# A change to a kernel

A Trainium2 kernel in Tile for eight cores. Each change is traced through the code before it is run; then its result is given, and at the end why.

## The inputs

From the reference program:

~~~python
D_MODEL = 1024
BATCH = 1
SEQ = 1024
DEPTH = 2
GRID_W = 64
CTX_LEN = 256
Q_BLOCK = 128
ROPE_THETA = 10000.0
EPS = 1e-6
GQA_HEADS = 16
GQA_KV_HEADS = 4
GQA_HEAD_DIM = D_MODEL // GQA_HEADS
GQA_GROUP = GQA_HEADS // GQA_KV_HEADS
MLA_HEADS = 16
MLA_NOPE_DIM = 64
MLA_ROPE_DIM = 32
MLA_V_DIM = 64
MLA_Q_RANK = 384
MLA_KV_RANK = 256
MLA_QK_DIM = MLA_NOPE_DIM + MLA_ROPE_DIM
D_FF = -(-8 * D_MODEL // (3 * 256)) * 256
N_MIXERS = 2
N_A = (DEPTH + 1) // 2
N_B = DEPTH // 2
kernel_name = "hybrid_gqa_mla_prefix_dit"
_drawn_inputs = setup_float32
def setup_float32(seed: int = 0) -> dict:
    key = jax.random.key(0)
    ks = jax.random.split(key, 24)
    def nrm(k, shape, scale):
        return jax.random.normal(k, shape, jnp.float32) * scale
    D = D_MODEL
    return {
        "x": nrm(ks[0], (BATCH, SEQ, D), 1.0),
        "c": nrm(ks[1], (BATCH, D), 1.0),
        "ctx": nrm(ks[2], (BATCH, CTX_LEN, D), 1.0),
        "c_ctx": nrm(ks[3], (D,), 1.0),
        "norm1": 1.0 + nrm(ks[4], (DEPTH, D), 0.02),
        "norm2": 1.0 + nrm(ks[5], (DEPTH, D), 0.02),
        "w_mod": nrm(ks[6], (DEPTH, D, 6 * D), 0.5 * D ** -0.5),
        "b_mod": nrm(ks[7], (DEPTH, 6 * D), 0.02),
        "w_gate_up": nrm(ks[8], (DEPTH, D, 2 * D_FF), D ** -0.5),
        "w_down": nrm(ks[9], (DEPTH, D_FF, D), D_FF ** -0.5),
        "gqa_w_qkv": nrm(ks[10], (N_A, D, (GQA_HEADS + 2 * GQA_KV_HEADS) * GQA_HEAD_DIM), D ** -0.5),
        "gqa_q_norm": 1.0 + nrm(ks[11], (N_A, GQA_HEAD_DIM), 0.02),
        "gqa_k_norm": 1.0 + nrm(ks[12], (N_A, GQA_HEAD_DIM), 0.02),
        "gqa_w_o": nrm(ks[13], (N_A, GQA_HEADS * GQA_HEAD_DIM, D), (GQA_HEADS * GQA_HEAD_DIM) ** -0.5),
        "mla_w_in": nrm(ks[14], (N_B, D, MLA_Q_RANK + MLA_KV_RANK + MLA_ROPE_DIM), D ** -0.5),
        "mla_q_a_norm": 1.0 + nrm(ks[15], (N_B, MLA_Q_RANK), 0.02),
        "mla_q_b": nrm(ks[16], (N_B, MLA_Q_RANK, MLA_HEADS * MLA_QK_DIM), MLA_Q_RANK ** -0.5),
        "mla_kv_a_norm": 1.0 + nrm(ks[17], (N_B, MLA_KV_RANK), 0.02),
        "mla_kv_b": nrm(ks[18], (N_B, MLA_KV_RANK, MLA_HEADS * (MLA_NOPE_DIM + MLA_V_DIM)), MLA_KV_RANK ** -0.5),
        "mla_w_o": nrm(ks[19], (N_B, MLA_HEADS * MLA_V_DIM, D), (MLA_HEADS * MLA_V_DIM) ** -0.5),
        "final_norm": 1.0 + nrm(ks[20], (D,), 0.02),
    }
def setup_float32(seed=0):
    import zlib
    import numpy as np
    out = dict(_drawn_inputs(seed))
    spreads = {}
    factors = {'ctx': 5.906,
     'norm1': 8.0,
     'norm2': 6.318,
     'gqa_q_norm': 8.0,
     'gqa_k_norm': 8.0,
     'mla_q_a_norm': 8.0,
     'mla_kv_a_norm': 8.0,
     'final_norm': 2.963}
    for name, (base, spread) in spreads.items():
        noise = np.random.default_rng([zlib.crc32(name.encode()), seed]).standard_normal(out[name].shape)
        drawn = base * np.exp(spread * noise) if base else spread * noise
        out[name] = __import__('jax').numpy.asarray(drawn.astype(out[name].dtype))
    for name, factor in factors.items():
        out[name] = (out[name] * factor).astype(out[name].dtype)
    return out
def setup_inputs():
    return {k: jnp.asarray(v).astype(jnp.bfloat16) for k, v in setup_float32(0).items()}
~~~

## The kernel

This version passes the check below. Parts that the changes do not touch are left out, as marked.

~~~python
from collections import deque
import numpy as np
from concourse import mybir
import concourse.bass as bass
ALL = ("core_a", "core_b", "hbm")
AF = mybir.ActivationFunctionType
OP = mybir.AluOpType
X = mybir.AxisListType.X
BF = mybir.dt.bfloat16
F16 = mybir.dt.float16
F32 = mybir.dt.float32
EPS = 1e-6
I32 = mybir.dt.int32
SU = 64.0
RS = 0.375
def input_shard_spec():
    return {
        "x": (None, ALL, None),
        "ctx": (None, ALL, None),
        "mla_q_b": (None, None, ALL),
        "mla_kv_b": (None, None, ALL),
    }
def rope_angles(rot_dim):
    n = rot_dim // 4
    inv = (10000.0 ** (-np.arange(n, dtype=np.float32) / np.float32(n))).astype(np.float32)
    row = np.repeat(np.arange(16, dtype=np.float32), 64)
    col = np.tile(np.arange(64, dtype=np.float32), 16)
    ang = np.concatenate([row[:, None] * inv, col[:, None] * inv], axis=-1).astype(np.float32)
    return np.cos(ang).astype(np.float32), np.sin(ang).astype(np.float32)
def kernel(tc, ins, outs):
    nc = tc.nc
    G = [list(range(8))]
    V, S, P, T, SP = nc.vector, nc.scalar, nc.gpsimd, nc.tensor, nc.sync
# ... lines 34 to 40 left out
    with tc.sbuf_pool(name="cst", bufs=1) as cst, tc.sbuf_pool(name="wring", bufs=9) as wring, \
            tc.sbuf_pool(name="act", bufs=1) as act, tc.sbuf_pool(name="tmp", bufs=2) as tmp, \
            tc.psum_pool(name="ps", bufs=1) as ps:
        def bank(tag, bufs, shape=(128, 512), dt=F32):
            return ps.tile(list(shape), dt, name=tag, tag=tag, bufs=bufs)
        def ps_s(shape=(128, 512), dt=F32):
            return bank("s", 2, shape, dt)
        def ps_a(shape=(128, 512), dt=F32):
            return bank("a", 3, shape, dt)
        def ps_pv(shape=(128, 512), dt=F32):
            return bank("pv", 1, shape, dt)
        def ps_m(shape=(128, 512), dt=F32):
            return bank("m", 1, shape, dt)
        mA_s = cst.tile([128, 4], F32, name="mA_s")
        mA_g = cst.tile([128, 8, 4], F32, name="mA_g")
        mB_s = cst.tile([128, 20], F32, name="mB_s")
        mB_g = cst.tile([128, 8, 20], F32, name="mB_g")
        KVF = 512 + 128 + 260 + 64
        kv_s = act.tile([128, KVF], F16, name="kv_s")
        kv_gf = act.tile([128, 8, 1024], F16, name="kv_g")
        kv_g = kv_gf[:, :, 0:KVF]
        lk_s = act.tile([128, 480], F16, name="lk_s")
        lk_gf = act.tile([128, 8, 512], F16, name="lk_g")
        lk_g = lk_gf[:, :, 0:480]
        lq_s = act.tile([128, 384], F16, name="lq_s")
        lq_gf = act.tile([128, 8, 512], F16, name="lq_g")
        lq_g = lq_gf[:, :, 0:384]
        y_s = act.tile([128, 8, 128], F16, name="y_s")
        y_g = act.tile([128, 8, 128], F16, name="y_g")
        ytok = act.tile([128, 16, 64], F16, name="ytok")
        o_s = ytok[:].rearrange("p h e -> p (h e)").bitcast(BF)
        o_g = kv_gf[:].bitcast(BF)
        r_s = act.tile([128, 162], F32, name="r_s")
# ... lines 74 to 78 left out
        ) as cc:
            def gather(slot, dst, src, repeat=None, rearrange=None):
                kw = dict(repeat=repeat) if repeat else dict(rearrange=rearrange)
                inc = cc.remote_dma_broadcast_einops(dst, src, remote_sem=cc.sems[slot], **kw)
                trig = cc.last_trigger
                cc.wait_inc(cc.sems[slot], inc, acquire=[dst])
                return trig
            def after(later, earlier):
                tc.add_manual_dep(later.ins, earlier.ins.name, mybir.DependencyInfo(mybir.DependencyClass.Sync, mybir.DependencyReason.DATA), reason="dma pacing")
            pid = nc.sync.partition_id()
            onesb = cst.tile([128, 128], BF, name="onesb")
            V.memset(onesb[:], 1.0)
            wconst = cst.tile([128, 512], BF, name="wconst")
            P.memset(wconst[:], 0.0)
            warm = cst.tile([128, 1], F32, name="warm")
# ... lines 94 to 96 left out
            vec = cst.tile([64, 128], BF, name="vec")
# ... lines 98 to 100 left out
            identf = cst.tile([128, 128], F32, name="identf")
            S.dma_start(out=identf[:], in_=identD[:, :])
            xt = ph0.tile([128, 1024], BF, name="xt")
            ct = ph0.tile([32, 1024], BF, name="ct")
            bmA = cst.tile([1, 256], BF, name="bmA")
            bmB = cst.tile([1, 1280], BF, name="bmB")
# ... lines 107 to 110 left out
            def wload(shape):
                n = int(np.prod(shape))
                if spare:
                    v = spare.pop(0)[:, 0:n]
                else:
                    v = wring.tile([128, 4096], BF, name="w", tag="w")[:, 0:n]
                if len(shape) == 2:
                    v = v.rearrange("p (a b) -> p a b", a=shape[0])
                if len(shape) == 3:
                    v = v.rearrange("p (a b c) -> p a b c", a=shape[0], b=shape[1])
                return v
            def qdma(dst, src):
                d = SP.dma_start(out=dst, in_=src)
                if len(queue) >= 3:
                    after(d, queue[-3])
                if hold[0] is not None:
                    after(d, hold[0])
                    hold[0] = None
                queue.append(d)
            def ld(src, shape, v=None):
                if v is None:
                    v = wload(shape)
                a = shape[0]
                step = max(1, a // 2) if int(np.prod(shape)) > 2048 else a
                for k in range(0, a, step):
                    e = min(a, k + step)
                    qdma(v[:, k:e], src[:, k:e])
                return v
# ... lines 139 to 148 left out
            gq = cst.tile([128, 64], BF, name="gq")
            gk = cst.tile([128, 64], BF, name="gk")
            P.dma_start(out=gq[:], in_=ins["gqa_q_norm"][:, :].partition_broadcast(128).rearrange("p a f -> p (a f)"))
            P.dma_start(out=gk[:], in_=ins["gqa_k_norm"][:, :].partition_broadcast(128).rearrange("p a f -> p (a f)"))
            tabA = cst.tile([128, 128], F32, name="tabA")
            SP.dma_start(out=tabA[:], in_=tokA[bass.ds(pid * 128, 128), :])
            tabB = cst.tile([128, 1024], F32, name="tabB")
            S.dma_start(out=tabB[64:128, :], in_=cosB[:, :])
            tabK = cst.tile([128, 128], F32, name="tabK")
# ... lines 158 to 160 left out
            identh = cst.tile([128, 128], F16, name="identh")
            identb = cst.tile([128, 128], BF, name="identb")
            V.tensor_copy(identh[:], identf[:])
            V.tensor_copy(identb[:], identf[:])
            sel4 = cst.tile([1, 4], BF, name="sel4")
# ... lines 166 to 170 left out
            ones1k = cst.tile([128, 128], BF, name="ones1k")
            V.memset(ones1k[:], 1.0 / 1024)
            ones256 = cst.tile([128, 128], BF, name="ones256")
            V.memset(ones256[:], 1.0 / 256)
            ones128 = cst.tile([128, 128], BF, name="ones128")
            V.memset(ones128[:], 1.0 / 128)
            epsl = cst.tile([1, 128], F32, name="epsl")
            V.memset(epsl[:, 0:128], EPS)
            epsm = cst.tile([2, 128], F32, name="epsm")
# ... lines 180 to 182 left out
            epsq = cst.tile([2, 162], F32, name="epsq")
# ... lines 184 to 186 left out
            epsr = cst.tile([1, 160], F32, name="epsr")
            V.memset(epsr[:], 1.0)
            def rsqrt(out, z, q=slice(0, 128)):
                sh = list(out.shape)
                a = tmp.tile([128, 162], F32, name="ra")[q, 0:sh[1]]
                b = tmp.tile([128, 162], F32, name="rb")[q, 0:sh[1]]
                V.tensor_scalar(a.bitcast(I32), z.bitcast(I32), -0.5, 1597463007.0, OP.mult, OP.add)
                V.tensor_tensor(b, a, a, OP.mult)
                V.tensor_tensor(b, b, z, OP.mult)
                V.scalar_tensor_tensor(b, b, -10.0 / 3.0, b, OP.add, OP.mult)
                V.scalar_tensor_tensor(out, b, 5.0, a, OP.add, OP.mult)
            def rsqrt_fine(out, z):
                sh = list(out.shape)
                a = tmp.tile([128, 162], F32, name="ra")[0:sh[0], 0:sh[1]]
                b = tmp.tile([128, 162], F32, name="rb")[0:sh[0], 0:sh[1]]
                V.tensor_scalar(a.bitcast(I32), z.bitcast(I32), -0.5, 1597463007.0, OP.mult, OP.add)
                for o in (a, out):
                    V.scalar_tensor_tensor(b, a, -0.5, a, OP.mult, OP.mult)
                    V.tensor_tensor(b, b, z, OP.mult)
                    V.scalar_tensor_tensor(o, b, 1.5, a, OP.add, OP.mult)
            vps = ps_m((128, 64), BF)
            T.transpose(vps[:, 0:16], vec[0:16, :], identb[0:16, 0:16])
            cT32 = cst.tile([128, 16], F32, name="cT32")
# ... lines 210 to 212 left out
            c4 = cst.tile([128, 8, 4], F16, name="c4")
# ... lines 214 to 219 left out
            vT = cst.tile([128, 64], F32, name="vT")
# ... lines 221 to 223 left out
            V.tensor_copy(vT[:, 59:61], vps2[:, 59:61])
            def gemv_mm(mp, w, b, nch):
                for c in range(nch):
                    for k in range(8):
                        T.matmul(mp[:, c, :], w[:, k, 128 * c:128 * c + 128], c4[:, k, :], start=(k == 0), stop=False)
                    T.matmul(mp[:, c, :], b[:, 128 * c:128 * c + 128], sel4[:], start=False, stop=True)
                return mp
            def gemv_ev(mp, dst, nch):
                mh = tmp.tile([128, 12], F32, name="mh")
                mv = mp[:, 0:nch].rearrange("p c (b h) -> p c b h", h=2)
                mhv = mh[:, 0:2 * nch].rearrange("p (c b) -> p c b", b=2)
                V.tensor_copy(mhv, mv[:, :, :, 0])
                V.tensor_tensor(dst.rearrange("p (c b) -> p c b", b=2), mv[:, :, :, 1], mhv, OP.add)
            gemv_ev(gemv_mm(ps_s((128, 6, 4)), wmA, bmA[:], 2), mA_s[:], 2)
            hold[0] = gather(0, mA_g[:], mA_s[:], repeat="R p f -> S p R f")
            w_q = [ld(wqkv[:, :, 512 * j:512 * j + 512], (8, 512)) for j in range(2)]
            wmB = ld(w[:, :, bass.ds(pid * 512 + 2048, 512)], (8, 512))
            w = kp(ins["w_mod"][1])
            wmC = [ld(w[:, :, bass.ds(pid * 768 + 384 * j, 384)], (8, 384)) for j in range(2)]
            SP.dma_start(out=bmB[:, 0:512], in_=ins["b_mod"][0:1, bass.ds(pid * 512 + 2048, 512)])
            SP.dma_start(out=bmB[:, 512:1280], in_=ins["b_mod"][1:2, bass.ds(pid * 768, 768)])
            def ab(sc, sh, nv, name):
                a = cst.tile([128, 2, 8], F32, name=name)
                V.tensor_scalar(a[:], sc, 1.0, RS, OP.add, OP.mult)
                V.tensor_tensor(a[:], a[:], vT[:, nv:nv + 8].unsqueeze(1).to_broadcast([128, 2, 8]), OP.mult)
                return a, sh
            def gsu(g, name):
                t = cst.tile([128, 2, 8], F32, name=name)
                V.tensor_scalar(t[:], g, SU, None, OP.mult)
                return t
            xT = act.tile([128, 8, 160], F32, name="xT")
            for h in range(2):
                tp = ps_a((128, 4, 160), BF)
                for k in range(4):
                    kk = 4 * h + k
                    T.transpose(tp[:, k, 0:128], xt[:, 128 * kk:128 * kk + 128], identb[:])
                    T.transpose(tp[:, k, 128:160], ct[:, 128 * kk:128 * kk + 128], identb[0:32, 0:32])
                (S.copy if h else V.tensor_copy)(xT[:, 4 * h:4 * h + 4, :], tp[:])
            def rstd_of(n, warm_n):
                rp = ps_m((128, 160))
                T.matmul(rp[:, 0:n], epsl[:, 0:128], epsr[:, 0:n], start=True, stop=False)
                for k in range(8):
                    sq = tmp.tile([128, 160], BF, name="sq", bufs=4)
                    S.activation(sq[:, 0:n], xT[:, k, 0:n], AF.Square)
                    T.matmul(rp[:, 0:n], ones1k[:], sq[:, 0:n], start=False, stop=(k == 7))
                if warm_n:
                    wp = ps_pv()
                    for i in range(warm_n):
                        T.matmul(wp[:], sq[:, 0:128], wconst[:], start=True, stop=True)
                r = tmp.tile([128, 160], F32, name="rstd")
                rsqrt(r[:, 0:n], rp[:, 0:n])
                return r
            hT = act.tile([128, 8, 160], F16, name="hT")
            hL = act.tile([128, 8, 160], F16, name="hL")
            def norm_mod(n, A, B, split=False, warm_n=9):
                r = rstd_of(n, warm_n)
                parts = [(0, slice(0, 128))] + ([(1, slice(128, 160))] if n == 160 else [])
                for k in range(8):
                    t = tmp.tile([128, 160], F32, name="nt", bufs=5)
                    (P if k in (2, 5) else V).tensor_tensor(t[:, 0:n], xT[:, k, 0:n], r[:, 0:n], OP.mult)
                    for b, sl in parts:
                        if split:
                            V.tensor_scalar(t[:, sl], t[:, sl], A[:, b, k:k + 1], B[:, b, k:k + 1], OP.mult, OP.add)
                        elif k in (1, 4, 7):
                            S.activation(hT[:, k, sl], t[:, sl], AF.Identity, bias=B[:, b, k:k + 1], scale=A[:, b, k:k + 1])
                        else:
                            (P if k in (2, 5) else V).tensor_scalar(hT[:, k, sl], t[:, sl], A[:, b, k:k + 1], B[:, b, k:k + 1], OP.mult, OP.add)
                    if split:
                        S.copy(hT[:, k, :], t[:])
                        P.tensor_tensor(hL[:, k, :], t[:], hT[:, k, :], OP.subtract)
            mA = mA_g[:].rearrange("p r (c b) -> p b (r c)", b=2)
            A, B = ab(mA[:, :, 8:16], mA[:, :, 0:8], 16, "A1_0")
            norm_mod(160, A, B, split=True, warm_n=0)
            kt_x = kv_s[:, 0:512].rearrange("p (g t) -> p g t", g=4)
            kt_c = kv_s[:, 512:640].rearrange("p (g t) -> p g t", g=4)
            v_x = kv_s[:, 640:900].rearrange("p (g e) -> p g e", e=65)
            vt_c = kv_s[:, 900:964].rearrange("p (j t) -> p j t", j=2)
            def rope_tab(g, name):
                ta = cst.tile([128, 128], F32, name=name)
                V.tensor_tensor(ta[:, 0:64], tabA[:, 0:64], g[:], OP.mult)
                V.tensor_tensor(ta[:, 64:96], tabA[:, 64:96], g[:, 32:64], OP.mult)
                V.tensor_tensor(ta[:, 96:128], tabA[:, 96:128], g[:, 0:32], OP.mult)
                return ta
            tq = rope_tab(gq, "tq")
            tk = rope_tab(gk, "tk")
            def run(gen):
                for _ in gen:
                    pass
            def qk_norm(p, nh, x, tab, g, lo, qd):
                src = ph0.tile([128, 8, 64], F32, name="qsrc")[:, 0:nh, :] if x else None
                sq = ph0.tile([128, 8, 64], F32, name="qsq")[:, 0:nh, :]
                t1 = ph0.tile([128, 8, 64], F32, name="qt1")[:, 0:nh, :]
                pv = p.rearrange("p (h e) -> p h e", e=64)
                S.activation(sq, pv, AF.Square, scale=0.125)
                if x:
                    S.copy(src, pv)
                yield
                ss = tmp.tile([128, 16], F32, name="qss")[:, 0:nh]
                rr = tmp.tile([128, 16], F32, name="qrr")[:, 0:nh]
                a = tmp.tile([128, 16], F32, name="qra")[:, 0:nh]
                b = tmp.tile([128, 16], F32, name="qrb")[:, 0:nh]
                V.reduce_sum(ss, sq, axis=X)
                if x:
                    bc = lambda ap, w: ap.unsqueeze(1).to_broadcast([128, nh, w])
                    t2 = ph0.tile([128, 8, 64], F32, name="qt2")[:, 0:nh, :]
                    P.tensor_tensor(t2[:, :, 0:32], src[:, :, 32:64], bc(tab[:, 64:96], 32), OP.mult)
                    P.tensor_tensor(t2[:, :, 32:64], src[:, :, 0:32], bc(tab[:, 96:128], 32), OP.mult)
                    V.tensor_tensor(t1, pv, bc(tab[:, 0:64], 64), OP.mult)
                else:
                    V.tensor_tensor(t1, pv, g[:, :].unsqueeze(1).to_broadcast([128, nh, 64]), OP.mult)
                yield
                V.tensor_scalar(ss, ss, EPS, None, OP.add)
                yield
                V.tensor_scalar(a.bitcast(I32), ss.bitcast(I32), -0.5, 1597463007.0, OP.mult, OP.add)
                yield
                for it, o in enumerate((a, rr)):
                    V.scalar_tensor_tensor(b, a, -0.5, a, OP.mult, OP.mult)
                    yield
                    V.tensor_tensor(b, b, ss, OP.mult)
                    if x and it == 0:
                        V.tensor_tensor(t1, t1, t2, OP.add)
                    yield
                    V.scalar_tensor_tensor(o, b, 1.5, a, OP.add, OP.mult)
                    yield
                rb = rr.unsqueeze(2).to_broadcast([128, nh, 64])
                if lo:
                    V.tensor_tensor(t1, t1, rb, OP.mult)
                    S.copy(qd[:, :, 0:64], t1)
                    V.tensor_tensor(qd[:, :, 64:96], t1[:, :, 0:32], qd[:, :, 0:32], OP.subtract)
                    V.tensor_tensor(qd[:, :, 97:128], t1[:, :, 32:63], qd[:, :, 32:63], OP.subtract)
                else:
                    V.tensor_tensor(qd[:, :, 0:64], t1, rb, OP.mult)
                    P.tensor_copy(qd[:, :, 64:96], qd[:, :, 0:32])
                    P.tensor_copy(qd[:, :, 97:128], qd[:, :, 32:63])
                yield
            def proj_tok(dst, sl, w, c0, c1):
                for k in range(8):
                    T.matmul(dst, hT[:, k, sl], w[:, k, c0:c1], start=(k == 0), stop=False)
                for k in range(8):
                    T.matmul(dst, hL[:, k, sl], w[:, k, c0:c1], start=False, stop=(k == 7))
            kvx = ps_s()
            proj_tok(kvx[:], slice(0, 128), w_kv, 0, 512)
            kvc = ps_s((128, 64))
            for i, h in enumerate((hT, hL)):
                for k in range(8):
                    for j in range(4):
                        T.matmul(kvc[32 * j:32 * j + 32, :], h[:, k, 128:160], w_kv[:, k, 64 * j:64 * j + 64], start=(i == 0 and k == 0), stop=(i == 1 and k == 7))
            vtc = ps_pv((128, 2, 32))
            for j in range(2):
                for k in range(8):
                    T.matmul(vtc[:, j, :], w_kv[:, k, 256 + 128 * j:384 + 128 * j], hT[:, k, 128:160], start=(k == 0), stop=(k == 7))
            kd = ph0.tile([128, 4, 128], F16, name="kd")
            kdc = ph0.tile([128, 1, 128], F16, name="kdc")
            P.memset(kd[:, :, 96:97], 1.0)
            P.memset(kdc[:, :, 96:97], 1.0)
            S.copy(v_x[:, :, 0:64], kvx[:, 256:512].rearrange("p (g e) -> p g e", e=64))
            S.copy(vt_c, vtc[:])
            gather(12, kv_g[:, :, 640:KVF], kv_s[:, 640:KVF], repeat="R p f -> S p R f")
            run(qk_norm(kvx[:, 0:256], 4, True, tk, gk, True, kd[:]))
            run(qk_norm(kvc[:], 1, False, None, gk, True, kdc[:]))
            qx0 = ps_a()
            proj_tok(qx0[:], slice(0, 128), w_q[0], 0, 512)
            ktp = ps_a((128, 5, 128), F16)
            for g in range(4):
                T.transpose(ktp[:, g, :], kd[:, g, :], identh[:])
            T.transpose(ktp[:, 4, :], kdc[:, 0, :], identh[:])
            V.tensor_copy(kv_s[:, 0:640].rearrange("p (g t) -> p g t", g=5), ktp[:])
            hold[0] = gather(2, kv_g[:, :, 0:640], kv_s[:, 0:640], repeat="R p f -> S p R f")
            qd = ph0.tile([128, 16, 128], F16, name="qd")
            qdc = ph0.tile([128, 4, 128], F16, name="qdc")
            qT = act.tile([128, 16, 128], F16, name="qT")
            qTc = act.tile([128, 4, 128], F16, name="qTc")
            P.memset(qd[:, :, 96:97], 0.0)
            P.memset(qdc[:, :, 96:97], 0.0)
            kct = act.tile([128, 4, 256], F16, name="kct")
            w_o0 = []
            def load_rows(w, nk, per):
                return [ld(kp(w)[:, k:min(nk, k + per), :], (min(nk, k + per) - k, 1024)) for k in range(0, nk, per)]
            def load_gu(i, j0=0, j1=11, h=None):
                w = kp(ins["w_gate_up"][i])
                out = []
                for j in range(j0, j1):
                    v = wload((2, 8, 256))
                    qdma(v[:, 0], w[:, :, 256 * j:256 * j + 256])
                    qdma(v[:, 1], w[:, :, 2816 + 256 * j:2816 + 256 * j + 256])
                    out.append(v)
                    if j == 0 and h is not None:
                        hold[0] = h
                return out
            w_o0 = load_rows(ins["gqa_w_o"][0], 8, 4)
            w_in = kp(ins["mla_w_in"][0])
            w_inb = cst.tile([128, 8 * 672], BF, name="w_inb")
            w_ikv = ld(w_in[:, :, 384:672], (8, 288), w_inb[:, 0:2304].rearrange("p (k f) -> p k f", k=8))
            w_iq = ld(w_in[:, :, 0:384], (8, 384), w_inb[:, 2304:5376].rearrange("p (k f) -> p k f", k=8))
            w_kvb = ld(kp(ins["mla_kv_b"][0]), (2, 256), cst.tile([128, 2, 256], BF, name="w_kvb")[:])
            w_qb = ld(kp(ins["mla_q_b"][0]), (3, 192), cst.tile([128, 3, 192], BF, name="w_qb")[:])
            M0, M1 = {}, {}
            bg = deque()
            def drain(t):
                while any(d <= t for d, _ in bg):
                    run(bg.popleft()[1])
            def tick():
                while bg:
                    try:
                        next(bg[0][1])
                        return
                    except StopIteration:
                        bg.popleft()
            LAG, N = 13, 40
            def attention(max_l, max_r, max_c, s_l, s_r, v_r, m_dst, finish, kdim, ticks):
                us, ss, pts, cur = {}, {}, {}, {}
                def umm(t):
                    g, u = t // 10, t % 10
                    h0, i = 2 * (u // 5), u % 5
                    sp = ps_a()
                    if i < 4:
                        T.matmul(sp[:], max_l(g, h0 + i // 2), max_r(g, i % 2), start=True, stop=True)
                    else:
                        for h in range(2):
                            T.matmul(sp[:, 256 * h:256 * h + 256], max_l(g, h0 + h), max_c(g), start=True, stop=True)
                    us[t] = sp
                def ured(t):
                    g, u = t // 10, t % 10
                    h0, i = 2 * (u // 5), u % 5
                    if u == 0:
                        cur["nm"] = tmp.tile([128, 4, 3], F32, name="nm", bufs=2)
                    nm, sp = cur["nm"], us.pop(t)
                    if i < 4:
                        V.reduce_max(nm[:, h0 + i // 2, i % 2:i % 2 + 1], sp[:], axis=X, negate=True)
                    else:
                        V.reduce_max(nm[:, h0:h0 + 2, 2:3], sp[:].rearrange("p (h f) -> p h f", h=2), axis=X, negate=True)
                    if u == 9:
                        cur["neg"] = tmp.tile([128, 4], F16, name="negm", bufs=2)
                        V.tensor_reduce(cur["neg"][:], nm[:], X, OP.min)
                def mset(g):
                    mp = bank("n", 1)
                    for h in range(4):
                        T.matmul(mp[96:97, 128 * h:128 * h + 128], cur["neg"][:, h:h + 1], identh[:], start=True, stop=True)
                    S.copy(m_dst(g), mp[96:97, :])
                def smm(e):
                    sp = ps_s() if e < N - 9 else ps_a()
                    T.matmul(sp[:], s_l(e // 10, e % 10), s_r(e // 10), start=True, stop=True)
                    ss[e] = sp
                def expo(e):
                    pt = tmp.tile([128, 512], F16, name="pt", bufs=4)
                    S.activation(pt[:], ss.pop(e)[:], AF.Exp, scale=kdim ** -0.5)
                    pts[e] = pt
                def pvmm(e):
                    g, kt = e // 10, e % 10
                    if kt == 0:
                        cur["pv"] = ps_pv((128, 4, 65))
                    pv, pt = cur["pv"], pts.pop(e)
                    for h in range(4):
                        T.matmul(pv[:, h, :], pt[:, 128 * h:128 * h + 128], v_r(g, kt), start=(kt == 0 and h == 0), stop=(kt == 9), skip_group_check=True)
                    if kt == 9:
                        rc = tmp.tile([128, 4], F32, name="rc", bufs=2)
                        V.reciprocal(rc[:], pv[:, :, 64])
                        finish(g, pv, rc)
                umm(0)
                for t in range(N + LAG + 2):
# ... lines 484 to 486 left out
                    if t < N:
                        ured(t)
                    if t % 10 == 1 and 1 <= t // 10 <= 4:
                        mset(t // 10 - 1)
                    e = t - LAG
# ... lines 492 to 497 left out
                    for _ in range(ticks(t)):
                        tick()
                while bg:
                    run(bg.popleft()[1])
            vc1 = act.tile([128, 2, 4, 65], F16, name="vc1")
            P.memset(vc1[:, :, :, 64:65], 1.0)
            vtg = act.tile([128, 2, 256], F16, name="vtg")
            yT = act.tile([128, 8, 160], F16, name="yT")
            def s_l0(g, kt):
                if kt < 8:
                    return kv_g[:, kt, 128 * g:128 * g + 128]
                return kct[:, g, 128 * (kt - 8):128 * (kt - 8) + 128]
            def v_r0(g, kt):
                if kt < 8:
                    return kv_g[:, kt, 640 + 65 * g:705 + 65 * g]
                return vc1[:, kt - 8, g, :]
            def q_turn(j, bank):
                for g in (2 * j, 2 * j + 1):
                    tp = bank((128, 4, 128), F16)
                    for h in range(4):
                        T.transpose(tp[:, h, :], qd[:, 4 * g + h, :], identh[:])
                    yield
                    S.copy(qT[:, 4 * g:4 * g + 4, :], tp[:])
                    yield
            def k_ctx(g):
                P.tensor_copy(kct[:, g, :].rearrange("p (r t) -> p r t", r=8), kv_g[:, :, 512 + 32 * g:544 + 32 * g])
            def v_ctx():
                for j in range(2):
                    P.tensor_copy(vtg[:, j, :].rearrange("p (r t) -> p r t", r=8), kv_g[:, :, 900 + 32 * j:932 + 32 * j])
                yield
                yield
                for t in range(2):
                    tp = ps_m((128, 256), F16)
                    for j in range(2):
                        T.transpose(tp[:, 128 * j:128 * j + 128], vtg[:, j, 128 * t:128 * t + 128], identh[:])
                    yield
                    V.tensor_copy(vc1[:, t, :, 0:64], tp[:].rearrange("p (g e) -> p g e", e=64))
                    yield
            def fin0(g, pv, rc):
                V.tensor_tensor(ytok[:, 4 * g:4 * g + 4, :], pv[:, :, 0:64], rc[:].unsqueeze(2).to_broadcast([128, 4, 64]), OP.mult)
                def turn():
                    tp = ps_m((128, 256), F16)
                    yv = ytok[:].rearrange("p h e -> p (h e)")
                    for j in range(2):
                        T.transpose(tp[:, 128 * j:128 * j + 128], yv[:, 256 * g + 128 * j:256 * g + 128 * j + 128], identh[:])
                    yield
                    V.tensor_copy(yT[:, 2 * g:2 * g + 2, 0:128], tp[:].rearrange("p (j t) -> p j t", j=2))
                    yield
                bg.append((999, turn()))
            def ctx_queries():
                qc = ps_m((128, 256))
                for hf in range(2):
                    wv = w_q[hf].rearrange("p k (g j e) -> p k j g e", g=2, j=4)
                    for i, h in enumerate((hT, hL)):
                        for k in range(8):
                            for j in range(4):
                                T.matmul(qc[32 * j:32 * j + 32, 128 * hf:128 * hf + 128], h[:, k, 128:160], wv[:, k, j], start=(i == 0 and k == 0), stop=(i == 1 and k == 7))
                            if k % 4 == 3:
                                yield
                yield from qk_norm(qc[:], 4, False, None, gq, False, qdc[:])
                yield
                tp = ps_m((128, 4, 128), F16)
                for g in range(4):
                    T.transpose(tp[:, g, :], qdc[:, g, :], identh[:])
                yield
                V.tensor_copy(qTc[:], tp[:])
                yield
                ngc = tmp.tile([128, 4], F16, name="ngc")
                for pr in range(2):
                    sp = ps_m((128, 2, 256))
                    for i in range(2):
                        T.matmul(sp[:, i, :], qTc[:, 2 * pr + i, :], kct[:, 2 * pr + i, :], start=True, stop=True)
                    yield
                    V.reduce_max(ngc[:, 2 * pr:2 * pr + 2], sp[:], axis=X, negate=True)
                    yield
                mp = ps_m()
                for g in range(4):
                    T.matmul(mp[96:97, 128 * g:128 * g + 128], ngc[:, g:g + 1], identh[:], start=True, stop=True)
                yield
                S.copy(qTc[96:97, :, :], mp[96:97, :])
                yield
                pts = []
                for pr in range(2):
                    s2 = ps_m((128, 2, 2, 128))
                    pt = tmp.tile([128, 2, 2, 128], F16, name="ptc")
                    for i in range(2):
                        for t in range(2):
                            T.matmul(s2[:, i, t, :], kct[:, 2 * pr + i, 128 * t:128 * t + 128], qTc[:, 2 * pr + i, :], start=True, stop=True)
                    yield
                    S.activation(pt[:], s2[:], AF.Exp, scale=0.125)
                    pts.append(pt)
                    yield
                pv = ps_m((128, 4, 65))
                for g in range(4):
                    for t in range(2):
                        T.matmul(pv[:, g, :], pts[g // 2][:, g % 2, t, :], vc1[:, t, g, :], start=(g == 0 and t == 0), stop=(t == 1), skip_group_check=True)
                yield
                rc = tmp.tile([128, 4], F32, name="rcc")
                V.reciprocal(rc[:], pv[:, :, 64])
                yield
                yc = tmp.tile([128, 4, 64], F16, name="yc")
# ... lines 599 to 601 left out
                for pr in range(2):
                    T.transpose(tp[:, pr, :], yc[:, 2 * pr:2 * pr + 2, :].rearrange("p g e -> p (g e)"), identh[:])
                yield
                for gp in range(2):
                    for h in range(4):
                        o = 64 * (h % 2)
                        b = 2 * gp + h // 2
                        (V.tensor_copy if h % 2 else S.copy)(yT[o:o + 64, b:b + 5:4, 128:160], tp[64 * gp:64 * gp + 64, :, 32 * h:32 * h + 32])
                    yield
            def mod_rest():
                gather(1, mB_g[:], mB_s[:], repeat="R p f -> S p R f")
                m0 = cst.tile([128, 2, 8, 4], F32, name="m0")
                m1 = cst.tile([128, 2, 8, 6], F32, name="m1")
                P.tensor_copy(m0[:].rearrange("p b r c -> p r c b"), mB_g[:, :, 0:8].rearrange("p r (c b) -> p r c b", b=2))
                P.tensor_copy(m1[:].rearrange("p b r c -> p r c b"), mB_g[:, :, 8:20].rearrange("p r (c b) -> p r c b", b=2))
                m0 = m0[:].rearrange("p b r c -> p b (r c)")
                m1 = m1[:].rearrange("p b r c -> p b (r c)")
                M0["g1"] = m0[:, :, 0:8]
                M0["A2"], M0["B2"] = ab(m0[:, :, 16:24], m0[:, :, 8:16], 32, "A2_0")
                M0["g2"] = gsu(m0[:, :, 24:32], "g2_0")
                M1["A1"], M1["B1"] = ab(m1[:, :, 8:16], m1[:, :, 0:8], 24, "A1_1")
                M1["g1"] = m1[:, :, 16:24]
                M1["A2"], M1["B2"] = ab(m1[:, :, 32:40], m1[:, :, 24:32], 40, "A2_1")
                M1["g2"] = gsu(m1[:, :, 40:48], "g2_1")
                yield
            ORDER = {mybir.EngineType.PE, mybir.EngineType.DVE, mybir.EngineType.Activation, mybir.EngineType.Pool}
            with tc.manual_schedule(engines=ORDER):
                qx1 = ps_a()
                proj_tok(qx1[:], slice(0, 128), w_q[1], 0, 512)
                n0 = qk_norm(qx0[:], 8, True, tq, gq, False, qd[:, 0:8, :])
                run(n0)
                n1 = qk_norm(qx1[:], 8, True, tq, gq, False, qd[:, 8:16, :])
                next(n1)
                gB = gemv_mm(ps_m((128, 6, 4)), wmB, bmB[:, 0:512], 4)
                next(n1)
                run(q_turn(0, ps_s))
                gemv_ev(gB, mB_s[:, 0:8], 4)
                gC = [gemv_mm(ps_s((128, 6, 4)), wmC[j], bmB[:, 512 + 384 * j:896 + 384 * j], 3) for j in range(2)]
                k_ctx(0)
                run(n1)
                for j in range(2):
                    gemv_ev(gC[j], mB_s[:, 8 + 6 * j:14 + 6 * j], 3)
                for g in range(1, 4):
                    k_ctx(g)
                bg.append((17, q_turn(1, ps_m)))
                bg.append((20, v_ctx()))
                bg.append((999, mod_rest()))
                bg.append((999, ctx_queries()))
                attention(
                    lambda g, h: qT[:, 4 * g + h, :],
                    lambda g, c: kv_g[:, 4 * c:4 * c + 4, 128 * g:128 * g + 128],
                    lambda g: kct[:, g, :],
                    s_l0,
                    lambda g: qT[:, 4 * g:4 * g + 4, :],
                    v_r0,
                    lambda g: qT[96:97, 4 * g:4 * g + 4, :],
                    fin0, 64, lambda t: 2 if t < 12 else 1)
            pool0.__exit__(None, None, None)
            pool1 = tc.sbuf_pool(name="ph1", bufs=1, reuse_waits="tile")
            ph1 = pool1.__enter__()
            def resid(p, k, n, gate):
                V.scalar_tensor_tensor(xT[:, k, 0:128], p[:, 0:128], gate[:, 0, k:k + 1], xT[:, k, 0:128], OP.mult, OP.add)
                if n == 160:
                    V.scalar_tensor_tensor(xT[:, k, 128:160], p[:, 128:160], gate[:, 1, k:k + 1], xT[:, k, 128:160], OP.mult, OP.add)
            def out_proj(w, y, n, gate):
                for m in range(8):
                    p = (ps_s if m % 2 else ps_a)((128, 160))
                    for k in range(8):
                        T.matmul(p[:, 0:n], w[k // 4][:, k % 4, 128 * m:128 * m + 128], y(k), start=(k == 0), stop=(k == 7))
                    resid(p, m, n, gate)
            out_proj(w_o0, lambda k: yT[:, k, :], 160, M0["g1"])
            su = ph1.tile([128, 22, 160], F16, name="su")
            def ffn(i, n, M, gu, final=None):
                dn = load_rows(ins["w_down"][i], 22, 4)
                norm_mod(n, M["A2"], M["B2"])
                for f in range(22):
                    w = gu[f // 2]
                    p = (ps_s if f % 2 else ps_a)((128, 2, 160))
                    for b in range(2):
                        for k in range(8):
                            T.matmul(p[:, b, 0:n], w[:, b, k, 128 * (f % 2):128 * (f % 2) + 128], hT[:, k, 0:n], start=(k == 0), stop=(k == 7))
                    sg = tmp.tile([128, 160], F32, name="sg", bufs=3)
                    S.activation(sg[:, 0:n], p[:, 0, 0:n], AF.Tanh, scale=0.5)
# ... lines 685 to 688 left out
                for m in range(8):
                    p = (ps_s if m % 2 else ps_a)((128, 160))
                    for f in range(22):
                        T.matmul(p[:, 0:n], dn[f // 4][:, f % 4, 128 * m:128 * m + 128], su[:, f, 0:n], start=(f == 0), stop=(f == 21))
# ... lines 693 to 695 left out
            wr = ph1.tile([128, 8, 128], BF, name="wr")
            P.memset(wr[:, :, 0:64], 0.0)
            KT = ph1.tile([128, 2, 1280], F16, name="KT")
            V1 = ph1.tile([128, 10, 2, 65], F16, name="V1")
# ... lines 700 to 704 left out
            qb = ph1.tile([128, 3, 2, 128], BF, name="qb")
# ... lines 706 to 711 left out
            QT = qT[:].rearrange("p (j a) t -> p j (a t)", j=2)
            lct = vtg
            rcol = cst.tile([128, 2], F32, name="rcol")
            def lkr(k, c):
                if c < 2:
                    return lk_g[:, 4 * c:4 * c + 4, 160 * k:160 * k + 128]
                return lct[:, k, :]
            def rkv(c):
                if c < 2:
                    return r_g[0:64, 4 * c:4 * c + 4, 0:128]
                return r_g[0:64, :, 128:160]
            def rq(c, lo=64, hi=128):
                return r_g[lo:hi, 4 * c:4 * c + 4, 0:128]
            def fold(ap, c):
                return ap.rearrange("p (r t) -> p r t", r=4 if c < 2 else 8)
            kvv = w_kvb.rearrange("p k (h e) -> p k h e", h=2)
            def kt_mm(p, j, c):
                w = 512 if c < 2 else 256
                for k in range(2):
                    T.matmul(p[0:64, 0:w], w_kvb[:, k, 128 * j:128 * j + 64], lkr(k, c), start=(k == 0), stop=(k == 1))
            def qt_mm(p, j, c):
                for k in range(3):
                    T.matmul(p[:], qb[:, k, j, :], lq_g[:, 4 * c:4 * c + 4, 128 * k:128 * k + 128], start=(k == 0), stop=(k == 2))
            def q_rope(p, j, c):
                sl = slice(512 * c, 512 * c + 512)
                rt = tmp.tile([128, 512], F16, name="rt")
                V.tensor_tensor(rt[64:128, :], p[64:128, :], tabB[64:128, sl], OP.mult)
                yield
                V.tensor_tensor(QT[64:96, j, sl], rt[64:96, :], rt[96:128, :], OP.add)
                yield
            def prod_k(j, bank):
                for c in range(3):
                    w = 512 if c < 2 else 256
                    sl = slice(512 * c, 512 * c + w)
                    p = bank()
                    kt_mm(p, j, c)
                    yield
                    S.copy(KT[0:64, j, sl], p[0:64, 0:w])
                    P.tensor_tensor(fold(KT[0:64, j, sl], c), fold(KT[0:64, j, sl], c), rkv(c), OP.mult)
                    yield
            def prod_kr(j):
                P.tensor_copy(KT[64:96, j, 0:1024].rearrange("p (r t) -> p r t", r=8), lk_g[64:96, :, 320:448])
                return P.tensor_copy(KT[64:96, j, 1024:1280].rearrange("p (r t) -> p r t", r=8), lk_g[64:96, :, 448:480])
            def prod_v():
                for q4 in range(3):
                    tiles = list(range(4 * q4, min(10, 4 * q4 + 4)))
                    p = ps_m((128, 4, 2, 64))
                    for i, kt in enumerate(tiles):
                        for k in range(2):
                            l = lk_g[:, kt, 160 * k:160 * k + 128] if kt < 8 else lct[:, k, 128 * (kt - 8):128 * (kt - 8) + 128]
                            T.matmul(p[:, i, :, :], l, kvv[:, k, :, 64:128], start=(k == 0), stop=(k == 1))
                    yield
                    for i, kt in enumerate(tiles):
                        S.activation(V1[:, kt, :, 0:64], p[:, i], AF.Identity, scale=r_g[:, kt, 160:161] if kt < 8 else rcol[:, kt - 8:kt - 7])
                    yield
            def prod_q(j, c, bank):
                p = bank()
                qt_mm(p, j, c)
                yield
                sl = slice(512 * c, 512 * c + 512)
                qn = tmp.tile([128, 512], F16, name="qn", bufs=1)
                S.copy(qn[64:128, :], p[0:64, :])
                P.tensor_tensor(fold(QT[0:64, j, sl], c), fold(qn[64:128, :], c), rq(c), OP.mult)
                yield from q_rope(p, j, c)
# ... lines 776 to 778 left out
            def heat(n):
                wp = ps_pv()
                for i in range(n):
                    T.matmul(wp[:], sq[:, 0:128], wconst[:], start=True, stop=True)
            with tc.manual_schedule(engines=ORDER):
# ... lines 784 to 789 left out
                rt = tmp.tile([128, 512], F16, name="rt")
# ... lines 791 to 794 left out
                for j in range(2):
                    sq = tmp.tile([128, 160], BF, name="sq", bufs=4)
# ... lines 797 to 803 left out
                for j in range(3):
                    sq = tmp.tile([128, 160], BF, name="sq", bufs=4)
# ... lines 806 to 839 left out
            def more_gu():
                spare.append(w_inb[:])
                spare.append(lk_gf[:].rearrange("p r f -> p (r f)").bitcast(BF))
                spare.append(lq_gf[:].rearrange("p r f -> p (r f)").bitcast(BF))
                gu1.extend(load_gu(1, 7, 11))
                yield
            yt1 = ytok[:].rearrange("p (c j) e -> p c j e", j=2)
            def fin1(g, pv, rc):
                j, c = g // 2, g % 2
                V.tensor_tensor(yt1[:, 4 * c:4 * c + 4, j, :], pv[:, :, 0:64], rc[:].unsqueeze(2).to_broadcast([128, 4, 64]), OP.mult)
                def turn():
                    tp = ps_m((128, 4, 128), F16)
                    for i in range(4):
                        T.transpose(tp[:, i, :], yt1[:, 4 * c + i, :, :].rearrange("p j e -> p (j e)"), identh[:])
                    yield
                    V.tensor_copy(y_s[:, 4 * c:4 * c + 4, :], tp[:])
                    yield
                if j == 1:
                    bg.append((999, turn()))
# ... lines 859 to 877 left out
            def final(dn):
                gate = M1["g2"]
                for hf in range(2):
# ... lines 881 to 884 left out
                    T.matmul(ssp[q], epsl[:, 0:64], epsr[:, 0:1], start=True, stop=False)
                    def tail(m, sq, ob):
                        T.matmul(ssp[q], sq[:], ones1k[:, 0:1], start=False, stop=(m == 7))
                        T.transpose(tp[q, m, :], ob[:], identb[:])
                    late = None
                    for m in range(8):
# ... lines 891 to 894 left out
                        sq = tmp.tile([128, 64], BF, name="sqf", bufs=4)
                        S.activation(sq[:], xT[:, m, q], AF.Square)
                        ob = tmp.tile([128, 64], BF, name="ob", bufs=4)
# ... lines 898 to 902 left out
                    r = tmp.tile([128, 1], F32, name="rf")
# ... lines 904 to 912 left out
~~~

## The check

Each version is built for the chip and then run in the instruction-level simulator with its race detector on. The run must end, and the outputs must be finite and agree with the reference within bounds. A version can fail by a data race, a semaphore race, a deadlock, NaN or inf, wrong values, a read of memory that it has not written, or a refusal by the build. The simulator fills memory that was never written with NaN and refuses most reads of bytes that still belong to an earlier tile. Tile gives a tile its slot at its first write; tiles of one tag take their slots in the order in which the code first writes them, while other ready work may be reordered; a deadlock over slots is found when the kernel is built.

## Change 1, to the kernel above

~~~diff
--- before.py
+++ after.py
@@ -311,8 +311,8 @@
                     pass
             def qk_norm(p, nh, x, tab, g, lo, qd):
                 src = ph0.tile([128, 8, 64], F32, name="qsrc")[:, 0:nh, :] if x else None
-                sq = ph0.tile([128, 8, 64], F32, name="qsq")[:, 0:nh, :]
-                t1 = ph0.tile([128, 8, 64], F32, name="qt1")[:, 0:nh, :]
+                sq = ph0.tile([128, 1 if nh == 1 else 8, 64], F32, name="qsq%d" % (nh == 1))[:, 0:nh, :]
+                t1 = ph0.tile([128, 1 if nh == 1 else 8, 64], F32, name="qt1%d" % (nh == 1))[:, 0:nh, :]
                 pv = p.rearrange("p (h e) -> p h e", e=64)
                 S.activation(sq, pv, AF.Square, scale=0.125)
                 if x:
@@ -347,8 +347,10 @@
                     yield
                 rb = rr.unsqueeze(2).to_broadcast([128, nh, 64])
                 if lo:
+                    V.tensor_tensor(qd[:, :, 0:64], t1, rb, OP.mult)
+                    yield
                     V.tensor_tensor(t1, t1, rb, OP.mult)
-                    S.copy(qd[:, :, 0:64], t1)
+                    yield
                     V.tensor_tensor(qd[:, :, 64:96], t1[:, :, 0:32], qd[:, :, 0:32], OP.subtract)
                     V.tensor_tensor(qd[:, :, 97:128], t1[:, :, 32:63], qd[:, :, 32:63], OP.subtract)
                 else:
@@ -361,34 +363,7 @@
                     T.matmul(dst, hT[:, k, sl], w[:, k, c0:c1], start=(k == 0), stop=False)
                 for k in range(8):
                     T.matmul(dst, hL[:, k, sl], w[:, k, c0:c1], start=False, stop=(k == 7))
-            kvx = ps_s()
-            proj_tok(kvx[:], slice(0, 128), w_kv, 0, 512)
-            kvc = ps_s((128, 64))
-            for i, h in enumerate((hT, hL)):
-                for k in range(8):
-                    for j in range(4):
-                        T.matmul(kvc[32 * j:32 * j + 32, :], h[:, k, 128:160], w_kv[:, k, 64 * j:64 * j + 64], start=(i == 0 and k == 0), stop=(i == 1 and k == 7))
-            vtc = ps_pv((128, 2, 32))
-            for j in range(2):
-                for k in range(8):
-                    T.matmul(vtc[:, j, :], w_kv[:, k, 256 + 128 * j:384 + 128 * j], hT[:, k, 128:160], start=(k == 0), stop=(k == 7))
-            kd = ph0.tile([128, 4, 128], F16, name="kd")
-            kdc = ph0.tile([128, 1, 128], F16, name="kdc")
-            P.memset(kd[:, :, 96:97], 1.0)
-            P.memset(kdc[:, :, 96:97], 1.0)
-            S.copy(v_x[:, :, 0:64], kvx[:, 256:512].rearrange("p (g e) -> p g e", e=64))
-            S.copy(vt_c, vtc[:])
-            gather(12, kv_g[:, :, 640:KVF], kv_s[:, 640:KVF], repeat="R p f -> S p R f")
-            run(qk_norm(kvx[:, 0:256], 4, True, tk, gk, True, kd[:]))
-            run(qk_norm(kvc[:], 1, False, None, gk, True, kdc[:]))
-            qx0 = ps_a()
-            proj_tok(qx0[:], slice(0, 128), w_q[0], 0, 512)
-            ktp = ps_a((128, 5, 128), F16)
-            for g in range(4):
-                T.transpose(ktp[:, g, :], kd[:, g, :], identh[:])
-            T.transpose(ktp[:, 4, :], kdc[:, 0, :], identh[:])
-            V.tensor_copy(kv_s[:, 0:640].rearrange("p (g t) -> p g t", g=5), ktp[:])
-            hold[0] = gather(2, kv_g[:, :, 0:640], kv_s[:, 0:640], repeat="R p f -> S p R f")
+            ORDER = {mybir.EngineType.PE, mybir.EngineType.DVE, mybir.EngineType.Activation, mybir.EngineType.Pool}
             qd = ph0.tile([128, 16, 128], F16, name="qd")
             qdc = ph0.tile([128, 4, 128], F16, name="qdc")
             qT = act.tile([128, 16, 128], F16, name="qT")
@@ -396,6 +371,44 @@
             P.memset(qd[:, :, 96:97], 0.0)
             P.memset(qdc[:, :, 96:97], 0.0)
             kct = act.tile([128, 4, 256], F16, name="kct")
+            kd = ph0.tile([128, 4, 128], F16, name="kd")
+            kdc = ph0.tile([128, 1, 128], F16, name="kdc")
+            P.memset(kd[:, :, 96:97], 1.0)
+            P.memset(kdc[:, :, 96:97], 1.0)
+            kvx = ps_s()
+            kvc = ps_s((128, 64))
+            vtc = ps_pv((128, 2, 32))
+            qx0 = ps_a()
+            with tc.manual_schedule(engines=ORDER):
+                proj_tok(kvx[:], slice(0, 128), w_kv, 0, 512)
+                for i, h in enumerate((hT, hL)):
+                    for k in range(8):
+                        for j in range(4):
+                            T.matmul(kvc[32 * j:32 * j + 32, :], h[:, k, 128:160], w_kv[:, k, 64 * j:64 * j + 64], start=(i == 0 and k == 0), stop=(i == 1 and k == 7))
+                for j in range(2):
+                    for k in range(8):
+                        T.matmul(vtc[:, j, :], w_kv[:, k, 256 + 128 * j:384 + 128 * j], hT[:, k, 128:160], start=(k == 0), stop=(k == 7))
+                proj_tok(qx0[:], slice(0, 128), w_q[0], 0, 512)
+                nk = qk_norm(kvx[:, 0:256], 4, True, tk, gk, True, kd[:])
+                nkc = qk_norm(kvc[:], 1, False, None, gk, True, kdc[:])
+                next(nk)
+                next(nkc)
+                S.copy(v_x[:, :, 0:64], kvx[:, 256:512].rearrange("p (g e) -> p g e", e=64))
+                S.copy(vt_c, vtc[:])
+                for gen in (nk, nkc):
+                    next(gen)
+                gather(12, kv_g[:, :, 640:KVF], kv_s[:, 640:KVF], repeat="R p f -> S p R f")
+                more = True
+                while more:
+                    more = False
+                    for gen in (nk, nkc):
+                        more = next(gen, "end") != "end" or more
+                ktp = ps_a((128, 5, 128), F16)
+                for g in range(4):
+                    T.transpose(ktp[:, g, :], kd[:, g, :], identh[:])
+                T.transpose(ktp[:, 4, :], kdc[:, 0, :], identh[:])
+                V.tensor_copy(kv_s[:, 0:640].rearrange("p (g t) -> p g t", g=5), ktp[:])
+                hold[0] = gather(2, kv_g[:, :, 0:640], kv_s[:, 0:640], repeat="R p f -> S p R f")
             w_o0 = []
             def load_rows(w, nk, per):
                 return [ld(kp(w)[:, k:min(nk, k + per), :], (min(nk, k + per) - k, 1024)) for k in range(0, nk, per)]
@@ -624,7 +637,6 @@
                 M1["A2"], M1["B2"] = ab(m1[:, :, 32:40], m1[:, :, 24:32], 40, "A2_1")
                 M1["g2"] = gsu(m1[:, :, 40:48], "g2_1")
                 yield
-            ORDER = {mybir.EngineType.PE, mybir.EngineType.DVE, mybir.EngineType.Activation, mybir.EngineType.Pool}
             with tc.manual_schedule(engines=ORDER):
                 qx1 = ps_a()
                 proj_tok(qx1[:], slice(0, 128), w_q[1], 0, 512)
@@ -633,16 +645,15 @@
                 n1 = qk_norm(qx1[:], 8, True, tq, gq, False, qd[:, 8:16, :])
                 next(n1)
                 gB = gemv_mm(ps_m((128, 6, 4)), wmB, bmB[:, 0:512], 4)
+                gC = [gemv_mm(ps_s((128, 6, 4)), wmC[j], bmB[:, 512 + 384 * j:896 + 384 * j], 3) for j in range(2)]
                 next(n1)
-                run(q_turn(0, ps_s))
+                for g in range(4):
+                    k_ctx(g)
+                run(q_turn(0, lambda *a: bank("n", 1, *a)))
                 gemv_ev(gB, mB_s[:, 0:8], 4)
-                gC = [gemv_mm(ps_s((128, 6, 4)), wmC[j], bmB[:, 512 + 384 * j:896 + 384 * j], 3) for j in range(2)]
-                k_ctx(0)
-                run(n1)
                 for j in range(2):
                     gemv_ev(gC[j], mB_s[:, 8 + 6 * j:14 + 6 * j], 3)
-                for g in range(1, 4):
-                    k_ctx(g)
+                bg.append((11, n1))
                 bg.append((17, q_turn(1, ps_m)))
                 bg.append((20, v_ctx()))
                 bg.append((999, mod_rest()))
~~~

### Trace

1. Hunks in order.
 - `qk_norm`: `qsq`/`qt1` split into tags `qsq0`/`qt10` (8 rows) and `qsq1`/`qt11` (1 row) in `ph0`.
 - `lo` branch: `V.tensor_tensor(qd...)` replaces `S.copy`; two yields added.
 - K/V projection block moved into a `manual_schedule`, after the `qd`, `qT`, `kct` setup; `qx0` projected earlier; two norms interleaved; `gather` 12 and 2 inside.
 - `ORDER` defined earlier.
 - Second block: `gC` (tag `s`) before `q_turn(0)`, which moves to tag `n`; all `k_ctx` earlier; the rest of `n1` becomes a `bg` entry with deadline 11.

2. New tags. `nh` takes 4, 1, 8, 8 and 4. Only `kvc` has `nh == 1`, so it gets `[128, 1, 64]` sliced `0:1`. `src` and `t2` exist only for `x`, so `nkc` touches neither. Does interleaving let `nk` and `nkc` share storage? `qsq`/`qt1` differ by tag; `qss`, `qrr`, `qra`, `qrb` come from `tmp`, whose `bufs=2` gives each generator its own slot. The next user, `n0`, first writes after both generators are exhausted. Growth is 2 × 64 × 4 = 512 bytes per partition; the total cannot be formed from the printed lines.

3. `lo` arithmetic. `qd[:, :, 0:64]` receives t1·rr rounded to F16, read from the unscaled `t1`. After the yield `V.tensor_tensor(t1, t1, rb, OP.mult)` scales `t1` once. The two subtracts then form t1·rr minus its F16 rounding, as before. Is `t1` scaled twice in either product? No: the first multiply writes only `qd`. Column 96 keeps its memset 1.0, since writes cover 0:64, 64:96 and 97:128.

4. Generator driving. Each generator yields at Square, at reduce, at the EPS add, at the bit trick, six times in the loop, twice in `lo` and once at the end: 13. Each is advanced twice by hand; `more = next(gen, "end") != "end" or more` evaluates `next` first, so neither is short-circuited. `yield` gives None, so the loop makes 11 live rounds and one in which both return "end". Both finish before the transposes into `ktp` are emitted.

5. First block, in-order engines.
 - PE: `kvx`, `kvc`, `vtc`, `qx0`, then five transposes waiting on V.
 - ACT: Square(kvx), copy src, Square(kvc), `v_x`, `vt_c`.
 - V: reduce and `t1` for each, then the chain, then the `kv_s` copy after PE.
 - Pool: two `t2` products, gather 12, gather 2.

 Could a Pool wait inside `gather` hold up something gather 2 needs? The only Pool work in the norms is `t2`, emitted by the second `next(nk)`, before gather 12; the `lo` branch has no Pool instruction. Gather 12 needs `v_x` and `vt_c`, both issued ahead of it on ACT. Every core triggers 12 before 2, so no circle forms. Who fills column 64 of `v_x` is in left-out lines; the diff moves no such writer.

6. PSUM in the first block. The tags total 2+3+1+1+1 = 8 banks. `kvx` and `kvc` take both `s` slots, `vtc` takes `pv`, `qx0` and `ktp` two of `a`. ACT reads `kvx[:, 256:512]` and V reads `kvx[:, 0:256]` in one bank; the PSUM page of the Trainium skill says two engines in one bank and quadrant collide, even reading. These are ordinary accesses to a tracked tile, which Tile serializes per bank; no critical section is opened. `kvc` keeps its four quadrant groups, each with one first matmul carrying `start`.

7. Second block, slots. `qx1` is the third recent `a` tile. `umm(0)` can reuse `qx0`'s slot, whose last reader is stage two of `n0`, already run. Does the deferred `n1` still hold `qx1`? Its reads of `pv` are Square and copy (first `next`) and `t1` (second `next`), both before attention. What remains uses `ph0` and `tmp` storage only. `gC` takes the two `s` slots of `kvx` and `kvc`, whose readers lie in block one; `gemv_ev` reads both before `smm` first asks for `s`. `gB` on `m` is read before `q_turn(1, ps_m)`.

8. Does moving `gC` ahead of `q_turn(0)` on PE close a cycle? `wmC` loads depend on queue pacing and the slot 0 gather, requested before `w_o0` takes ring slots. Nothing there needs `qT`. PE only waits longer.

9. Tag `n`. In the lambda, `bank` resolves to the outer function; q_turn's parameter of that name is local to `q_turn`. `bank("n", 1, (128, 4, 128), F16)` is 1024 bytes, inside one bank. Two turns through one slot: PE transposes g=0, ACT copies, PE transposes g=1, ACT copies. `mset(0)` asks for `n` at t=11, later on both engines.

10. `k_ctx` order on Pool: `n0` copies, `n1`'s `t2`, four `k_ctx` reading `kv_g` columns 512:640 after gather 2, then `n1`'s two `qd` copies. All precede the first `kct` matmul in emission. The `qd` copies wait behind gather 2, which does not depend on them.

11. Deferred `n1`: 11 yields, two taken, nine left. At two ticks per trip it is exhausted about t=4 or 5, and the next tick passes to `q_turn(1)`. Could `q_turn(1)` read `qd` rows 8 to 15 early? `tick` advances only `bg[0]`, and `drain` runs `popleft` to exhaustion, so the queue is FIFO. `qT` groups 2 and 3 are due by 17; group 2's maxima start at t=20. The ACT copy of row 96 for groups 2 and 3 precedes `mset(2)` at t=31. `v_ctx`, deadline 20, precedes kt=8 of group 0 at about t=21.

12. `ctx_queries` reuses `qsq0`, `qt10` and `n0`'s `tmp` slots. It stands behind `n1` in `bg`, so its writes follow `n1`'s last reads. It starts some trips later and is finished before `out_proj`. Parts of `attention` and `ctx_queries` are left out; the printed lines show no dependency on the old timing.

13. Weighing. No printed line yields a race, a cycle, an unwritten read or an altered value. The riskiest access is the delayed write of `qd` rows 8 to 15 ahead of `q_turn(1)`, closed by `bg.append((11, n1))` standing before `bg.append((17, q_turn(1, ps_m)))`. Residual doubt lies in 512 bytes of `ph0` and in the gathers now under manual order, a form `mod_rest` also has. A pass is forecast.

Verdict before the run: it passes the check (chance of passing: 81 in 100).

### Result

The version passed the check.

## Why change 1 passed

A near version deadlocked:

~~~text
concourse.bass_interp.DeadlockException: Deadlock detected!
Tile qt1_505 (needed by I-523, InstTensorTensor from kernel.py::333) is waiting for a slot of tag 'qt1' (without tag= or offset=, a tile's tag is its name) of pool 'ph0' (bufs=1); all of that tag's slots are held by qt1_501.
Tile qss_604 (needed by I-608, InstTensorReduce from kernel.py::325) is waiting for a slot of tag 'qss' (without tag= or offset=, a tile's tag is its name) of pool 'tmp' (bufs=2); all of that tag's slots are held by qss_509, qss_518.
[cut]
~~~

From that version to this one:

~~~diff
--- before.py
+++ after.py
@@ -312,6 +312,6 @@
             def qk_norm(p, nh, x, tab, g, lo, qd):
                 src = ph0.tile([128, 8, 64], F32, name="qsrc")[:, 0:nh, :] if x else None
-                sq = ph0.tile([128, 8, 64], F32, name="qsq")[:, 0:nh, :]
-                t1 = ph0.tile([128, 8, 64], F32, name="qt1")[:, 0:nh, :]
+                sq = ph0.tile([128, 1 if nh == 1 else 8, 64], F32, name="qsq%d" % (nh == 1))[:, 0:nh, :]
+                t1 = ph0.tile([128, 1 if nh == 1 else 8, 64], F32, name="qt1%d" % (nh == 1))[:, 0:nh, :]
                 pv = p.rearrange("p (h e) -> p h e", e=64)
                 S.activation(sq, pv, AF.Square, scale=0.125)
~~~

The weak point is the new lock-step of `nk` and `nkc` under `tc.manual_schedule(engines=ORDER)`, which keeps DVE in written order. Each generator fills `t1` in its second stage and last reads it in the two closing subtracts.

In the near version both took tag `qt1` of `ph0`, with one slot. The message says `qt1_505`, needed by I-523, an InstTensorTensor, waits while `qt1_501` holds that slot. The diff puts `def qk_norm` at line 312, so line 333 is the product of `pv` and `g` in the branch without `x`, which in this block only `nkc` takes: `qt1_505` is its tile, and `qt1_501` is that of `nk`, opened just before. In DVE order that product stands before the rest of `nk`'s chain, including the subtracts that would free `qt1_501`. DVE would therefore wait for its own later instructions. The `qss_604` entry is likely a consequence: both `tmp` slots are held by unfinished norms.

`name="qt1%d" % (nh == 1)` gives `kvc`'s norm its own tag, `qt11`, so the product finds a slot. The message does not name `qsq`; its single slot would be freed by `nk`'s reduce, which stands earlier on DVE, so splitting it is not what the message demands (not run).

The earlier kernel was protected by `run(qk_norm(kvx` completing before `run(qk_norm(kvc` was written. The deciding rule comes from the message and from Tile's slot rule.

On a chip. No chip run of this version is shown, and a pass in the simulator leaves that open.

The trace in hindsight. The forecast was right. Step 2 decided it: it saw that the interleaved norms "differ by tag". It treated this as shared storage and did not follow the one-slot wait into a DVE deadlock, and step 13 ranked the delayed `qd` write as riskiest instead.

Step 10 is false in "All precede the first `kct` matmul in emission". `n1` has nine yields left, and at two ticks a trip its `qd` copies are emitted by the ninth tick, at t=4. `ured(4)` in that trip, ahead of the ticks, already pops the result of `umm(4)`, which uses `max_c`, that is `kct`. The four `k_ctx` do precede it; the order of the copies is harmless.

Steps 11 and 12 rest partly on left-out lines. The pass settles the doubts about 512 bytes of `ph0` and the gathers under manual order, for this build and simulator.

To carry over. When two generators are interleaved under a fixed engine order, check each single-slot tag they share: if the second first write stands before the first tile's last use on that engine, the build deadlocks.
